# A change to a kernel

A Trainium2 kernel in Tile. Each change is traced through the code before it is run; then its result is given, and at the end why.

## The inputs

From the reference program:

~~~python
D_MODEL = 1024
BATCH = 1
SEQ = 1024
DEPTH = 1
DEC_BATCH = 1
DEC_SEQ = 64
PAST_LEN = 512
CHUNK = 64
Q_BLOCK = 128
SB_HEADS = 8
SB_HEAD_DIM = 64
SB_WIDTH = SB_HEADS * SB_HEAD_DIM
ML_HEADS = 4
ML_HEAD_DIM = 128
ML_WIDTH = ML_HEADS * ML_HEAD_DIM
CONV_W = 4
D_FF = -(-8 * D_MODEL // (3 * 256)) * 256
EPS = 1e-6
IN_SPLITS = (SB_WIDTH, SB_WIDTH, SB_WIDTH,
             2 * ML_WIDTH,
             ML_WIDTH, ML_WIDTH,
             ML_HEADS, ML_HEADS,
             D_MODEL, D_MODEL)
IN_WIDTH = 3 * SB_WIDTH + 4 * ML_WIDTH + 2 * ML_HEADS + 2 * D_MODEL
kernel_name = 'stickbreak_mlstm_parallel_adaln_stream_step'
_drawn_inputs = setup_inputs
def setup_inputs(seed: int = 0) -> dict:
    key = jax.random.key(seed)
    ks = iter(jax.random.split(key, 40))
    f32 = jnp.float32
    def nrm(shape, scale):
        return jax.random.normal(next(ks), shape, f32) * scale
    def gain(shape):
        return 1.0 + nrm(shape, 0.02)
    b_if = jnp.concatenate([nrm((DEPTH, ML_HEADS), 0.1),
                            jnp.linspace(3.0, 6.0, ML_HEADS, dtype=f32)[None, :] + nrm((DEPTH, ML_HEADS), 0.1)], axis=-1)
    return {
        'x_prompt': nrm((BATCH, SEQ, D_MODEL), 1.0),
        'x_sample': nrm((DEC_BATCH, DEC_SEQ, D_MODEL), 1.0),
        'c_prompt': nrm((BATCH, D_MODEL), 1.0),
        'c_sample': nrm((DEC_BATCH, D_MODEL), 1.0),
        'cache_sb_k': nrm((DEPTH, DEC_BATCH, PAST_LEN, SB_HEADS, SB_HEAD_DIM), 1.0),
        'cache_sb_v': nrm((DEPTH, DEC_BATCH, PAST_LEN, SB_HEADS, SB_HEAD_DIM), 1.0),
        'state_mlstm_C': nrm((DEPTH, DEC_BATCH, ML_HEADS, ML_HEAD_DIM, ML_HEAD_DIM), 0.3),
        'state_mlstm_n': nrm((DEPTH, DEC_BATCH, ML_HEADS, ML_HEAD_DIM), 0.3),
        'state_mlstm_m': nrm((DEPTH, DEC_BATCH, ML_HEADS), 1.0),
        'state_conv': nrm((DEPTH, DEC_BATCH, CONV_W - 1, 2 * ML_WIDTH), 1.0),
        'norm1_g': gain((DEPTH, D_MODEL)),
        'norm2_g': gain((DEPTH, D_MODEL)),
        'w_ada': nrm((DEPTH, D_MODEL, 6 * D_MODEL), 0.5 * D_MODEL ** -0.5),
        'b_ada': nrm((DEPTH, 6 * D_MODEL), 0.02),
        'w_in': nrm((DEPTH, D_MODEL, IN_WIDTH), D_MODEL ** -0.5),
        'b_if': b_if,
        'w_conv': nrm((DEPTH, CONV_W, 2 * ML_WIDTH), CONV_W ** -0.5),
        'b_conv': nrm((DEPTH, 2 * ML_WIDTH), 0.02),
        'ml_norm_g': gain((DEPTH, ML_WIDTH)),
        'w_a': nrm((DEPTH, SB_WIDTH, D_MODEL), SB_WIDTH ** -0.5),
        'w_b': nrm((DEPTH, ML_WIDTH, D_MODEL), ML_WIDTH ** -0.5),
        'w_out': nrm((DEPTH, D_MODEL, D_MODEL), D_MODEL ** -0.5),
        'w_ff_gate': nrm((DEPTH, D_MODEL, D_FF), D_MODEL ** -0.5),
        'w_ff_up': nrm((DEPTH, D_MODEL, D_FF), D_MODEL ** -0.5),
        'w_ff_down': nrm((DEPTH, D_FF, D_MODEL), D_FF ** -0.5),
        'final_g': gain((D_MODEL,)),
    }
def setup_inputs(seed=0):
    import zlib
    import numpy as np
    out = dict(_drawn_inputs(seed))
    spreads = {}
    factors = {'cache_sb_k': 6.349,
     'cache_sb_v': 3.602,
     'norm2_g': 8.0,
     'ml_norm_g': 27.449,
     'final_g': 7.764}
    for name, (base, spread) in spreads.items():
        noise = np.random.default_rng([zlib.crc32(name.encode()), seed]).standard_normal(out[name].shape)
        drawn = base * np.exp(spread * noise) if base else spread * noise
        out[name] = __import__('jax').numpy.asarray(drawn.astype(out[name].dtype))
    for name, factor in factors.items():
        out[name] = (out[name] * factor).astype(out[name].dtype)
    return out
~~~

## The kernel

This version passes the check below. Parts that the changes do not touch are left out, as marked.

~~~python
from contextlib import ExitStack
import concourse.bass as bass
import concourse.tile as tile
from concourse import mybir
from concourse.masks import make_identity
from concourse._compat import with_exitstack
F32 = mybir.dt.float32
F32R = mybir.dt.float32r
AF = mybir.ActivationFunctionType
ALU = mybir.AluOpType
AX = mybir.AxisListType
P = 128
NS = 64
NP = 1024
T = NS + NP
D = 1024
KB = 8
# ... lines 18 to 21 left out
FFB = 22
NF = 10
HT = T // 2
QT = T // 4
XW = 3 + NS + 3 + NP
CW = XW - 3
SIZES = dict(xn=T, xt=D, xj=D, x=XW, acc=CW, sg=9 * P, vf=T, vx=9 * 129, og=T, W=9 * P, hn=9 * 129, nat=9 * P, vst=9 * P,
             qs=T, kh=T, kl=T, vs=8 * P, craw=512, be=1024, re=1025, ya=T)
@with_exitstack
def trunk(ctx, tc, a, o, dbg=None, stop=None):
# ... lines 32 to 34 left out
    wp = ctx.enter_context(tc.tile_pool(name="wp", bufs=3))
    up = ctx.enter_context(tc.tile_pool(name="up", bufs=16, side="right"))
    dram = ctx.enter_context(tc.tile_pool(name="scr", bufs=1, space=bass.MemoryType.DRAM))
# ... lines 38 to 41 left out
    def hi_pool(out, in_):
        nc.gpsimd.tensor_scalar(out, in_, 1.0, 0.0, ALU.mult, ALU.add)
# ... lines 44 to 47 left out
    def w_unit(fills, name):
        raw = wp.tile([P, KB, P], F32, tag="wr", name=f"wr_{name}")
        for dst, src in fills(raw):
            nc.sync.dma_start(dst, src)
# ... lines 52 to 56 left out
    def cols(w, c0, n=P):
        return w[:, c0 : c0 + n].rearrange("(kb p) n -> p kb n", p=P)
    def mm3(ps, wh, wl, xh, xl, first, last):
        nc.tensor.matmul(ps, wh, xh, start=first, stop=False)
        nc.tensor.matmul(ps, wh, xl, start=False, stop=False)
        nc.tensor.matmul(ps, wl, xh, start=False, stop=last)
    def rsqrt_cols(pool, out, v, n, tag):
# ... lines 64 to 68 left out
        nc.vector.tensor_scalar(s, s, -0.5, 1.5, ALU.mult, ALU.add)
# ... lines 70 to 79 left out
    nc.gpsimd.affine_select(out=tri, in_=ones, compare_op=ALU.is_ge, fill=0.0, base=0,
                            pattern=[[1, P]], channel_multiplier=-1)
    amask = const.tile([P, P], F32, name="amask")
    nc.gpsimd.affine_select(out=amask, in_=ones, compare_op=ALU.is_ge, fill=0.0, base=-1,
                            pattern=[[-1, P]], channel_multiplier=1)
    nc.vector.tensor_scalar(amask, amask, -1.0, 1e30, ALU.add, ALU.mult)
# ... lines 86 to 89 left out
    nc.vector.tensor_scalar(mmask, tri, -1.0, 1e30, ALU.add, ALU.mult)
# ... lines 91 to 98 left out
    def rows(ap):
        return ap.rearrange("a (b p) -> (a b) p", p=P)
    def c1col(i):
        return c1T[:, i : i + 1]
    w_conv = lambda j, b: c1col(j * 8 + b)
    b_conv = lambda b: c1col(32 + b)
    n1g = lambda b: c1col(40 + b)
    n2g = lambda b: c1col(48 + b)
    b_ada = lambda i: c1col(80 + i)
    mlg = lambda h: c2T[:, h : 1 + h]
    fgc = lambda m: c2T[:, 8 + m : 9 + m]
    wif_raw = const.tile([P, KB, 8], F32, name="wif_raw")
    wif = const.tile([P, KB, 2, 8], F32R, name="wif")
    bif = const.tile([P, 8], F32, name="bif")
    ya_d = dram.tile([3, P, T], F32, name="ya_d")
    yb_d = dram.tile([4, P, T], F32, name="yb_d")
    ga_d = dram.tile([KB, P, T], F32, name="ga_d")
    gb_d = dram.tile([KB, P, T], F32, name="gb_d")
    pb_d = dram.tile([KB, P, T], F32, name="pb_d")
    nm_d = dram.tile([36, P], F32, name="nm_d")
    KH = D // 2
    NFC = NF * P
    HC = NFC // 2
    wsum_d = {x: dram.tile([KH, 2, HC + 1], F32, name=f"wsum{x}_d") for x in (1, 2, 3, 4)}
    def wpart(w, half, c):
# ... lines 124 to 156 stand in the diff
        n = 1
        for d in shape[1:]:
            n *= d
        t = cur["sb"].tile([P, SIZES[tag]], dtype, tag=tag, name=name, bufs=bufs)
        v = t[: shape[0], :n]
        if len(shape) == 3:
            v = v.rearrange("p (x y) -> p x y", y=shape[2])
        return v
    def bank(tag, name, bufs=2):
        return cur["ps"].tile([P, 512], F32, tag=tag, name=name, bufs=bufs)
    cur = {}
    def open_phase(name):
        st = ExitStack()
        cur["sb"] = st.enter_context(tc.tile_pool(name=f"sb_{name}", bufs=1, reuse_waits="tile"))
        cur["ps"] = st.enter_context(tc.tile_pool(name=f"ps_{name}", bufs=1, space=PSUM, reuse_waits="tile"))
        return st
    px = ExitStack()
    xpool = px.enter_context(tc.tile_pool(name="xpool", bufs=2))
    C_s = xpool.tile([P, 4, 129], F32, tag="C_s", name="C_s", bufs=1)
    p0 = open_phase("start")
    def ada_blocks(blocks, tag, nb, load):
        n = len(blocks)
        i0, step = blocks[0], blocks[-1] - blocks[0]
        ps = bank(tag, f"ps_ada{i0}", nb)
        for b, i in enumerate(blocks):
# ... lines 182 to 191 left out
        dst = mod[:, i0 : i0 + step + 1, :]
        bias = c1T[:, 80 + i0 : 81 + i0 + step]
        if n == 2:
            dst, bias = dst[:, ::step, :], bias[:, ::step]
        nc.vector.tensor_reduce(
            dst, ps[:, 256 : 256 + n * P].rearrange("p (b g c) -> p b c g", b=n, c=32)[:, :, 0:2, :], axis=AX.X, op=ALU.add)
        nc.vector.tensor_add(dst, dst, bias[:, :, None].to_broadcast([P, n, 2]))
    xts = [up.tile([P, T], F32, tag="u", name=f"xt{j}")[: TILES[j][1], 0:D] for j in range(9)]
    uh, ul = [], []
    for k in range(KB):
        uh.append(up.tile([P, T], F32R, tag="u", name=f"uh{k}"))
        ul.append(up.tile([P, T], F32R, tag="u", name=f"ul{k}"))
    def ada_pair(kb):
        ada_blocks((kb, 8 + kb), "s0", 2, lambda i: small([P, KB, P], f"wada{i}", "wa", bufs=10))
        nc.vector.tensor_scalar(A1[:, kb, :], mod[:, 8 + kb, :], 1.0, n1g(kb), ALU.add, ALU.mult)
    warm = small([P, 2], "warm", "warm", bufs=1)
    nc.scalar.activation(warm[:, 0:1], ones[:, 0:1], AF.Sigmoid)
    c0 = small([16, P], "c0", "c0", bufs=1)
    nc.sync.dma_start(c0[0:8, :], rows(a["c_prompt"]))
    nc.sync.dma_start(c0[8:16, :], rows(a["c_sample"]))
    for j in range(9):
        nc.sync.dma_start(xts[j], x_s if j == 0 else x_p[(j - 1) * P : j * P, :])
    c1 = small([P, P], "c1", "c1", bufs=1)
    nc.sync.dma_start(c1[0:32, :], rows(a["w_conv"][0]))
    nc.sync.dma_start(c1[32:40, :], rows(a["b_conv"]))
    nc.sync.dma_start(c1[40:48, :], rows(a["norm1_g"]))
    nc.sync.dma_start(c1[48:56, :], rows(a["norm2_g"]))
    nc.sync.dma_start(c1[56:80, :], rows(a["state_conv"][0, 0]))
    nc.sync.dma_start(c1[80:128, :], rows(a["b_ada"]))
    sg = small([16, P], "c_sig", "c_sig")
    nc.scalar.activation(sg, c0, AF.Sigmoid)
    nc.scalar.activation(warm[0:16, 1:2], sg[:, 0:1], AF.Sqrt)
    nc.vector.tensor_mul(c0, c0, sg)
    psc = bank("s0", "ps_c0")
    nc.tensor.transpose(psc[:, 0:16], c0, ident[0:16, 0:16])
# ... lines 227 to 229 left out
    def norm_x(c):
# ... lines 231 to 233 left out
        for i, j in enumerate(CTILES[c]):
            L = TILES[j][1]
            junk = small([P, D], f"xj{j}", "xj", bufs=1)
            nc.scalar.activation(junk[:L], xts[j], AF.Square, accum_out=ss[:L, i : i + 1])
        v = small([P, 3], f"xv{c}", "xv")
        nc.vector.tensor_scalar(v, ss, 1.0 / D, EPS, ALU.mult, ALU.add)
# ... lines 240 to 242 left out
        for i, j in enumerate(CTILES[c]):
            L = TILES[j][1]
# ... lines 245 to 265 left out
    class Pair:
        pass
    pairs = [Pair() for _ in range(4)]
    heads = [Pair() for _ in range(4)]
    qk_d = dram.tile([4, 2, 2, P, T], F32, name="qk_d")
    v_d = dram.tile([4, 2, P, 9, P], F32, name="v_d")
# ... lines 272 to 288 left out
    def unit(name, fills, evac, alloc=None):
        wh, wl = w_unit(fills, name)
        if alloc:
            alloc()
        for c, (s, e) in enumerate(CHUNKS):
# ... lines 294 to 297 left out
            yield
    def w_cols(c0):
        return lambda raw: [(raw, cols(w_in, c0))]
# ... lines 301 to 303 left out
    def to_natural(srcT, dst, name, nb=2):
        for c in range(3):
# ... lines 306 to 309 left out
            if c == 0:
                nc.scalar.copy(dst[:64, 0, :], ps[:64, 0:P])
                nc.scalar.copy(dst[:, 1:3, :], ps[:, P : 3 * P].rearrange("p (x y) -> p x y", y=P))
            else:
                nc.scalar.copy(dst[:, 3 * c : 3 * c + 3, :], ps[:, : 3 * P].rearrange("p (x y) -> p x y", y=P))
    def store_nat(nat, outp, outs, c0):
        nc.sync.dma_start(outs[:, c0 : c0 + P], nat[:64, 0, :])
        nc.sync.dma_start(outp[:, c0 : c0 + P].rearrange("(c t) d -> t c d", t=P), nat[:, 1:9, :])
    def stick(zps, n, mask, name, scale=0.125):
# ... lines 319 to 324 left out
        for ps, c0, w in reversed(zps):
            nc.scalar.activation(rest[:, c0 : c0 + w], ps, AF.Sigmoid, scale=-scale)
            nc.scalar.activation(beta[:, c0 : c0 + w], ps, AF.Sigmoid, scale=scale)
# ... lines 328 to 338 left out
    def k_post(p):
# ... lines 340 to 342 left out
        yield
    def v_post(p):
# ... lines 345 to 347 left out
        for i in range(2):
            vst = slot([P, 9, P], f"vst{p}_{i}", "vst", 1, F32R)
            for r, c in ((slice(0, 64), slice(0, 1)), (slice(0, P), slice(1, 9))):
# ... lines 351 to 355 left out
        yield
    def load_head(p, i):
        r = slice(64 * i, 64 * i + 64)
# ... lines 359 to 362 left out
        for half in range(2):
            o_ = slice(64 * half, 64 * half + 64)
# ... lines 365 to 369 left out
    def attention(p):
        c0 = p * P
        hd = [load_head(p, i) for i in range(2)]
        vx = small([P, 5, 2, P], f"vx{p}", "vx", F32R, bufs=1)
        def load_cache(src, name):
            craw = slot([P, 512], f"{name}{p}", "craw", 1)
            nc.sync.dma_start(craw.rearrange("p (c d) -> p c d", d=P), src[:, c0 : c0 + P].rearrange("(c t) d -> t c d", t=P))
# ... lines 377 to 383 left out
        def sample():
# ... lines 385 to 408 left out
            yield
# ... lines 410 to 428 left out
            for i in range(2):
                r = slice(64 * i, 64 * i + 64)
# ... lines 431 to 436 left out
            yield
        for i in range(2):
            qs, kh, kl, vs = hd[i]
            for m in range(4):
                avs = []
                for t in (2 * m, 2 * m + 1):
# ... lines 443 to 445 left out
                    for k0 in range(0, n, 512):
                        w = min(512, n - k0)
                        z = bank("z", f"z{p}_{i}_{t}_{k0}")
                        nc.tensor.matmul(z[:, :w], q, kh[:, NS + k0 : NS + k0 + w], start=True, stop=False)
                        nc.tensor.matmul(z[:, :w], q, kl[:, NS + k0 : NS + k0 + w], start=False, stop=True)
                        zps.append((z[:, :w], k0, w))
                    avs.append(stick(zps, n, amask, f"{p}_{i}_{t}"))
                    yield
# ... lines 454 to 473 left out
                qc = slice(NS + 256 * m, NS + 256 * (m + 1))
# ... lines 475 to 477 left out
                if p == 3 and i == 1:
                    qc = slice(0 if m == 0 else NS + 256 * m, NS + 256 * (m + 1))
                    hi_act(yh[3][:, qc], ya[:, qc])
                    lo_dve(yl[3][:, qc], ya[:, qc], yh[3][:, qc])
                yield
            if i == 0:
                yield from sample()
# ... lines 485 to 494 left out
    def gates_if():
        pre = slot([16, T], "ifr", "vf", 2)
        for c, (s, e) in enumerate(CHUNKS):
# ... lines 498 to 502 left out
            yield
        ps = bank("m", "ps_ift")
# ... lines 505 to 511 left out
        for r, c in ((slice(0, 64), slice(0, 1)), (slice(0, P), slice(1, 9))):
# ... lines 513 to 515 left out
            for dst, k in ((icol, 0), (x, 4)):
                nc.vector.tensor_add(dst[r, c], g[r, c, k : k + 4], bif[r, None, k : k + 4].to_broadcast([r.stop, n, 4]))
        yield
        t = small([P, 9, 4], "g_t", "g1", bufs=1)
# ... lines 520 to 530 left out
        for k in (13.0, 11.0, 9.0, 7.0, 5.0, 3.0):
            nc.vector.scalar_tensor_tensor(q, q, 1.0 / k, d, ALU.add, ALU.mult)
        nc.vector.scalar_tensor_tensor(q, q, 1.0, sq, ALU.add, ALU.mult)
        nc.vector.tensor_scalar_min(x, x, 0.0)
        nc.vector.scalar_tensor_tensor(x, q, -2.0, x, ALU.mult, ALU.add)
        nc.vector.memset(x[64:128, 0, :], 0.0)
        yield
        ps = bank("m", "ps_b")
# ... lines 539 to 541 left out
        ps = bank("m", "ps_bl")
# ... lines 543 to 546 left out
        ps = bank("m", "ps_at")
# ... lines 548 to 555 left out
        ps = bank("m", "ps_am")
# ... lines 557 to 565 left out
        for h in range(4):
            nc.vector.tensor_tensor_scan(mn[:, 1:9, h], amr[:, 1:9, h], bl[:, 1:9, h], 0.0, ALU.max, ALU.add)
# ... lines 568 to 570 left out
        ps = bank("m", "ps_mcb")
        nc.tensor.matmul(ps[:, 0:36], ones[0:1, :], fl(mc), start=True, stop=True)
        nc.vector.tensor_copy(fl(mcb), ps[:, 0:36])
        ps = bank("m", "ps_mcc")
# ... lines 575 to 579 left out
        ps = bank("m", "ps_nm")
# ... lines 581 to 585 left out
        yield
# ... lines 587 to 607 left out
    def conv(h, w):
# ... lines 609 to 613 left out
        for j in (1, 2, 3):
            nc.vector.scalar_tensor_tensor(acc, x[:, j : j + CW], w_conv(j, b), acc, ALU.mult, ALU.add)
# ... lines 616 to 627 left out
    def mlstm(h):
        st = heads[h]
        qT, kT = conv(h, 0), conv(h, 1)
        yield
# ... lines 632 to 643 left out
        for c, (_, L) in enumerate(TILES):
# ... lines 645 to 650 left out
        yield
        for c, (_, L) in enumerate(TILES):
# ... lines 653 to 675 left out
            else:
                nc.vector.scalar_tensor_tensor(Cn, C, dc[:, c : c + 1], pn[:, 320:449], ALU.mult, ALU.add)
# ... lines 678 to 687 left out
            yield
# ... lines 689 to 697 left out
        nc.vector.tensor_reduce(mx, sq, axis=AX.X, op=ALU.add)
        nc.vector.tensor_scalar(mx, mx, 1.0 / P, EPS, ALU.mult, ALU.add)
        rsqrt_cols(cur["sb"], rd, mx, 9, "h")
        nc.vector.tensor_mul(hm, hm, rd[:, :, None].to_broadcast([P, 9, P]))
        yield
        yb = slot([P, T], f"yb{h}", "sg", 2)
        for c in range(3):
# ... lines 705 to 707 left out
            for tt in CTILES[c]:
                L = TILES[tt][1]
# ... lines 710 to 713 left out
        yield
    def w_cols(c0):
        return lambda raw: [(raw, cols(w_in, c0))]
    def gate_unit(b, c0, dst, name):
        def fin(ps, s, e):
            t = small([P, 384], f"gt_{name}{b}_{s}", "gt", bufs=cur["gt"])
            nc.scalar.activation(t[:, : e - s], ps[:, : e - s], AF.Sigmoid)
            nc.sync.dma_start(dst[b][:, s:e], t[:, : e - s])
        return unit(f"{name}{b}", w_cols(c0 + b * P), fin)
    def in_unit(name, c0, i, evac, alloc):
        return unit(name, w_cols(c0), lambda ps, s, e: evac(*i, ps, s, e), lambda: alloc(*i))
# ... lines 725 to 733 left out
    def ada_unit(i):
        ada_blocks((i,), "d", cur["d"], lambda i: wp.tile([P, KB, P], F32, tag="wr", name=f"wada{i}"))
        if 32 <= i < 40:
            b = i - 32
            nc.vector.tensor_scalar(A2[:, b, :], mod[:, i, :], 1.0, n2g(b), ALU.add, ALU.mult)
        yield
    def chain(gens):
        for g in gens:
            yield from g
    def run(consumer, dense, nsteps, nd):
        n = 0.0
        done = False
        if nd == 0:
            for _ in consumer:
                pass
            done = True
        for _ in dense:
# ... lines 751 to 754 left out
        for _ in consumer:
            pass
# ... lines 757 to 760 left out
    nc.tensor.transpose(psc[:, 0:P], c1, ident)
# ... lines 762 to 783 left out
    c2 = small([16, P], "c2", "c0", bufs=1)
# ... lines 785 to 796 left out
        ps = bank("t", f"ps_c0{h}", 3)
# ... lines 798 to 800 left out
    for u in [gates_if()] + ml_units(0)[2:]:
        for _ in u:
            pass
    sums = [(x, k, c) for x, k in ((1, 0), (3, 0), (1, 1), (2, 0), (2, 1), (3, 1), (4, 0), (4, 1)) for c in range(2)]
    for h in range(4):
# ... lines 806 to 814 left out
        for i, g in enumerate([q_, k_, kp, v_, vp] + m_):
            dense.append(g)
            if i < len(said) and said[i] and sums:
                dense.append(sum_step(*sums.pop(0), said[i]))
        run(mlstm(h), chain(dense), 14, 23 if h < 3 else 17)
    ps = bank("t", "ps_cvo", 3)
# ... lines 821 to 837 left out
    def y_tiles(b):
        yh[b] = up.tile([P, T], F32R, tag="u", name=f"yh{b}")
        yl[b] = up.tile([P, T], F32R, tag="u", name=f"yl{b}")
    def load_y(bs):
        raw = {}
        for b in bs:
            raw[b] = up.tile([P, T], F32, tag="u", name=f"yr{b}")
# ... lines 845 to 850 left out
    def wide_unit(w, r0, nb, q, name):
        ws = w_unit(lambda raw: [(raw.rearrange("p (k b) n -> p k (b n)", b=2)[:, :nb, :],
                                  w[r0 : r0 + nb * P, q * 256 : (q + 1) * 256].rearrange("(k p) n -> p k n", p=P))], name)
        return [x.rearrange("p (k b) n -> p k b n", b=2) for x in ws]
    def branch_b():
        for m in range(KB):
            if m % 2 == 0:
                wh, wl = wb0 if m == 0 else wide_unit(w_b, 0, 4, m // 2, f"wb{m}")
            for c, (s, e) in enumerate(CHUNKS):
# ... lines 860 to 869 left out
                yield
    gi, ai = 2, 2
    for p, (ng, na) in enumerate(((5, 6), (5, 8), (4, 8))):
        gs, ads = gates[gi : gi + ng], ada_left[ai : ai + na]
        gi, ai = gi + ng, ai + na
        fill = []
        for i in range(na):
            fill += gs[i : i + 1] + ads[i * na // ng : (i + 1) * na // ng]
        run(attention(p), chain(fill), 27, 0)
# ... lines 879 to 888 left out
    npl = ctx.enter_context(tc.tile_pool(name="npl", bufs=2, reuse_waits="tile"))
# ... lines 890 to 894 left out
    mp = m1.enter_context(tc.tile_pool(name="mp", bufs=32, reuse_waits="tile"))
    def mtile(name, dtype=F32R):
        return mp.tile([P, HT], dtype, tag="m", name=name)
# ... lines 898 to 900 left out
    for m in range(KB):
        if m % 2 == 0:
            wh, wl = wide_unit(w_a, 0, 4, m // 2, f"wa{m}")
        for c, (s, e) in enumerate(CHUNKS):
# ... lines 905 to 915 left out
            for lo, hi in ([(s, HT), (HT, e)] if s < HT < e else [(s, e)]):
                h = lo // HT
                src, r = gts[0][:, lo - s : hi - s], slice(lo - HT * h, hi - HT * h)
# ... lines 919 to 921 left out
    x1_d = dram.tile([KB, P, T], F32, name="x1_d")
    x1t = {}
    for h in range(2):
        for jp in range(2):
            for i in range(2):
                x1t[h, jp, i] = up.tile([P, T], F32, tag="u", name=f"x1_{h}_{jp}_{i}").rearrange("p (j t) -> p j t", j=2)
    acc = npl.tile([P, T], F32, tag="acc", name="acc", bufs=1)
    def x1v(m, s, e):
        h = s // HT
        return x1t[h, m % 4 // 2, m // 4][:, m % 2, s - HT * h : e - HT * h]
# ... lines 932 to 935 left out
    def wo_weights(m):
        xs = npl.tile([NS, P], F32, tag="dg", name=f"xs{m}", bufs=3)
        nc.sync.dma_start(xs, x_s[:, m * P : (m + 1) * P])
        xr = up.tile([P, T], F32, tag="u", name=f"xr{m}")[:, : 8 * P].rearrange("p (c d) -> p c d", d=P)
        nc.sync.dma_start(xr, x_p[:, m * P : (m + 1) * P].rearrange("(c t) d -> t c d", t=P))
        return w_unit(lambda raw: [(raw, cols(w_out, m * P))], f"wo{m}"), [xs] + [xr[:, j, :] for j in range(8)]
    def residual(m, c, xr):
# ... lines 943 to 945 left out
        for tt in CTILES[c]:
            L = TILES[tt][1]
            nc.tensor.transpose(pst[:, off : off + L], xr[tt], ident[:L, :L])
            off += L
        for lo, hi in ([(s, HT), (HT, e)] if s < HT < e else [(s, e)]):
            nc.scalar.copy(x1v(m, lo, hi), pst[:, lo - s : hi - s])
    def wo_mm(m, q, ws):
        (wh, wl), h, r = ws, q // 2, slice(QT * (q % 2), QT * (q % 2 + 1))
        ps = dbank(f"ps_wo{m}_{q}")
        for kb in range(KB):
            mm3(ps[:, :QT], wh[:, kb, :], wl[:, kb, :], mh[kb][h][:, r], ml[kb][h][:, r], kb == 0, kb == KB - 1)
        return ps
    def wo_evac(m, q, ps, first, last):
        s, e = QT * q, QT * (q + 1)
        for lo, hi, g in by_group(s, e):
            x = x1v(m, lo, hi)
            nc.vector.scalar_tensor_tensor(x, ps[:, lo - s : hi - s], mod[:, 16 + m, g : g + 1], x, ALU.mult, ALU.add)
        x = x1v(m, s, e)
# ... lines 964 to 966 left out
        sq = npl.tile([P, QT], F32, tag="sq2", name=f"sq{m}_{q}", bufs=4)
# ... lines 968 to 971 left out
    def wo_half(m, h, ws, first, last, after, xr=None):
        ps = []
        if xr:
            ps = [wo_mm(m, 2 * h + i, ws) for i in range(2)]
# ... lines 976 to 978 left out
        for i in range(2):
            sq.append(wo_evac(m, 2 * h + i, ps[i] if xr else wo_mm(m, 2 * h + i, ws), first, last))
            if i == 1:
                nc.sync.dma_start(x1_d[m][:, HT * h : HT * (h + 1)], x1v(m, HT * h, HT * (h + 1)))
            after(i)
        return sq
    def rstd(accs, c, name):
        pss = sbank(f"ps_ss{name}")
        v = npl.tile([P, 3], F32, tag="v2", name=f"v{name}")
# ... lines 988 to 990 left out
        for j, tt in enumerate(CTILES[c]):
            L = TILES[tt][1]
# ... lines 993 to 995 left out
        if c == 0:
            nc.vector.tensor_scalar(v[:64, 0:1], pss[:64, 0:1], 1.0 / D, EPS, ALU.mult, ALU.add)
            nc.vector.tensor_scalar(v[:, 1:3], pss[:, 1:3], 1.0 / D, EPS, ALU.mult, ALU.add)
        else:
            nc.vector.tensor_scalar(v, pss[:, 0:3], 1.0 / D, EPS, ALU.mult, ALU.add)
        r = npl.tile([P, 3], F32, tag="r2", name=f"r{name}", bufs=3)
        rsqrt_cols(npl, r, v, 3, "2")
        return r
    def rstd_rows(h, sq, rr, new_bank):
        pss = new_bank(f"ps_ss{h}")
        nt = -(-QT // P)
        v = npl.tile([P, 2 * nt], F32, tag="v6", name=f"v6{h}", bufs=1)
        nc.vector.memset(v, 1.0)
        cuts = [(i, j, P * j, min(P, QT - P * j)) for i in range(2) for j in range(nt)]
        for i, j, t0, L in cuts:
            xs = [acc[:, QT * (2 * h + i) : QT * (2 * h + i + 1)], sq[i]]
# ... lines 1012 to 1014 left out
        for i in range(2):
            nc.vector.tensor_scalar(v[:, nt * i : nt * i + nt - 1], pss[:, nt * i : nt * i + nt - 1], 1.0 / D, EPS, ALU.mult, ALU.add)
            L = QT - P * (nt - 1)
            j = nt * (i + 1) - 1
            nc.vector.tensor_scalar(v[:L, j : j + 1], pss[:L, j : j + 1], 1.0 / D, EPS, ALU.mult, ALU.add)
        r = npl.tile([P, 2 * nt], F32, tag="r6", name=f"r6{h}", bufs=1)
        rsqrt_cols(npl, r, v, 2 * nt, "6")
        yield
        for i in range(2):
            row = new_bank(f"ps_rr{h}_{i}")[:, :QT]
# ... lines 1025 to 1028 left out
            nc.scalar.copy(rr[:, i, :], row)
        yield
# ... lines 1031 to 1035 left out
    def modulate2(h, jp, r):
        x = [x1t[h, jp, i] for i in range(2)]
        rr = r.rearrange("p i t -> p (i t)")
        for i in range(2):
            nc.vector.tensor_mul(x[i], x[i], rr[:, None, :].to_broadcast([P, 2, HT]))
            for jj in range(2):
                kb = 2 * jp + jj + 4 * i
                for lo, hi, g in (by_group(0, HT) if h == 0 else [(0, HT, 0)]):
                    nc.scalar.activation(x[i][:, jj, lo:hi], x[i][:, jj, lo:hi], AF.Identity,
                                         bias=mod[:, 24 + kb, g : g + 1], scale=A2[:, kb, g : g + 1])
            yield
        b11, b12, b21, b22 = x[0][:, :, :QT], x[0][:, :, QT:], x[1][:, :, :QT], x[1][:, :, QT:]
        split(h, jp, 1, b11)
        nc.vector.tensor_sub(b11, b11, b12)
        yield
        t2 = npl.tile([P, HT], F32, tag="t2", name=f"t2_{h}_{jp}", bufs=1).rearrange("p (j t) -> p j t", j=2)
        nc.vector.tensor_add(t2, b22, b11)
        split(h, jp, 5, b11)
        yield
        nc.vector.tensor_sub(b11, t2, b21)
        split(h, jp, 6, t2)
        yield
        nc.vector.tensor_sub(b12, b22, b12)
        split(h, jp, 7, b12)
        yield
        for p, src in ((2, b21), (3, b22), (4, b11)):
            split(h, jp, p, src)
            yield
    def op_tiles(h, p, wide):
        res = []
        for x in "hl":
            if wide:
                t = up.tile([P, T], F32R, tag="u", name=f"b{p}{x}_{h}").rearrange("p (i j t) -> p i j t", i=2, j=2)
                res.append([t[:, 0], t[:, 1]])
            else:
                res.append([mtile(f"b{p}{x}_{h}_{i}").rearrange("p (j t) -> p j t", j=2) for i in range(2)])
        ops[h, p] = res
    def step(gen):
        next(gen, None)
    order = (1, 6, 5, 7, 2, 3, 4)
    kept = {}
    for m in range(KB):
        kept[m], xr = wo_weights(m)
        sqs = wo_half(m, 0, kept[m], m == 0, m == KB - 1, lambda i: None, xr)
    for p in order:
        op_tiles(0, p, order.index(p) < 4)
    rows2 = [npl.tile([P, HT], F32, tag="rr", name=f"rr{h}", bufs=1).rearrange("p (i t) -> p i t", i=2) for h in range(2)]
    todo = chain([rstd_rows(0, sqs, rows2[0], sbank), modulate2(0, 0, rows2[0]), modulate2(0, 1, rows2[0])])
    def some(i):
        step(todo)
        if i == 1:
            step(todo)
    again = (7, 6, 5, 0, 1, 2, 3, 4)
    for m in again:
        ws = kept[m]
        if m < 5:
            raw = wp.tile([P, KB, P], F32, tag="wr", name=f"wr_wp{m}")
            nc.sync.dma_start(raw, cols(w_out, m * P))
            ws = [wp.tile([P, KB, P], F32R, tag=t, name=f"{t}_wp{m}") for t in ("wh", "wl")]
# ... lines 1095 to 1102 stand in the diff
        op_tiles(1, p, order.index(p) >= 5)
    banks.close()
    gst = ExitStack()
    gp = gst.enter_context(tc.tile_pool(name="gp", bufs=1, reuse_waits="tile"))
    gb = gst.enter_context(tc.tile_pool(name="gb", bufs=8, space=PSUM, reuse_waits="tile"))
    h_d = dram.tile([FFB, P, T], F32, name="h_d")
    tb_d = dram.tile([FP, P, T], F32, name="tb_d")
    tc_d = dram.tile([FP, P, T], F32, name="tc_d")
    def tq(tag, name):
        return gp.tile([P, QT], F32, tag=tag, name=name, bufs=1)
    def load_pair(i):
        def half(w, r):
            return w[r * KH : (r + 1) * KH, i * P : (i + 1) * P].rearrange("(k p) n -> p k n", p=P)
        def summed(x):
            c, o_ = divmod(i * P, HC)
            return wsum_d[x][:, c, o_ : o_ + P].rearrange("(k p) n -> p k n", p=P)
        res = {}
        if i >= NF:
            raws = []
            for w, nm in ((w_g, "g"), (w_u, "u")):
                raw = wp.tile([P, KB, P], F32, tag="wr", name=f"wr_{nm}{i}")
                nc.sync.dma_start(raw, cols(w, i * P))
                raws.append(raw)
            res[1], res[2], res[0], res[4] = raws[0][:, 0:4], raws[0][:, 4:8], raws[1][:, 0:4], raws[1][:, 4:8]
            return res
        src = {1: half(w_g, 0), 6: summed(2), 5: summed(1), 7: summed(3), 2: half(w_g, 1), 3: summed(4), 4: half(w_u, 1)}
        for k in range(4):
            if k < 3:
                raw = wp.tile([P, KB, P], F32, tag="wr", name=f"wr_{k}_{i}")
            else:
                raw = gp.tile([P, 4, P], F32, tag="S1", name=f"wr_{k}_{i}", bufs=1)
# ... lines 1134 to 1137 left out
    S = {}
    def weight_op(i, p, raw):
        def new(tag):
            return gp.tile([P, 4, P], F32, tag=tag, name=f"{tag}_{i}", bufs=1)
        if i < NF or p in (1, 2, 4):
            src = raw[p]
        elif p == 6:
            S[1], S[2] = new("S1"), new("S2")
            nc.gpsimd.tensor_add(S[1], raw[0], raw[4])
            nc.gpsimd.tensor_add(S[2], S[1], raw[1])
            src = S[2]
        elif p == 5:
            src = S[1]
        elif p == 7:
            src = new("S3")
            nc.gpsimd.tensor_add(src, raw[1], raw[0])
        else:
            src = new("S3")
            nc.gpsimd.tensor_add(src, raw[2], S[2])
        k = order.index(p)
        if k < 6:
            w = wp.tile([P, KB, P], F32R, tag="wh" if k < 3 else "wl", name=f"w{p}_{i}")
        else:
            w = npl.tile([P, T], F32R, tag="acc", name=f"w{p}_{i}", bufs=1)[:, : KB * P].rearrange("p (k n) -> p k n", n=P)
        w = w.rearrange("p (x j) n -> p x j n", x=2)
# ... lines 1163 to 1170 stand in the diff
        t = {}
        def evac(p):
            if p == 1:
                t["p1"] = tq("p1", f"p1_{i}_{h}")
                nc.scalar.copy(t["p1"], ba)
            elif p == 6:
                t["u2"] = tq("u2", f"u2_{i}_{h}")
                nc.vector.tensor_sub(t["u2"], t["p1"], bb)
            elif p == 5:
                nc.vector.tensor_add(h1, bc, t["u2"])
            elif p == 7:
                nc.vector.tensor_add(h1, bd, h1)
            elif p == 2:
# ... lines 1184 to 1190 stand in the diff
            else:
# ... lines 1192 to 1199 stand in the diff
                for k, (a, b) in enumerate(((0, oh), (0, ol), (1, oh))):
# ... lines 1201 to 1219 stand in the diff
    def dn_operand(p, k, raw):
        src, r = {1: (h_d[2 * k], 0), 2: (h_d[2 * k + 1], 0), 3: (h_d[2 * k + 1], 1), 5: (tb_d[k], 0),
                  7: (tb_d[k], 1), 4: (tc_d[k], 0), 6: (tc_d[k], 1)}[p]
        raw = raw.rearrange("p (h t) -> p h t", h=2)
        oh, ol = (x.rearrange("p (h t) -> p h t", h=2) for x in
                  (lambda t: (t[:, :HT], t[:, HT:]))(up.tile([P, T], F32R, tag="u", name=f"o{p}_{k}")))
        nc.sync.dma_start(raw, quarters(src)[:, :, r])
        hi_act(oh, raw)
        lo_dve(ol, raw, oh)
        dn[p, k] = oh, ol
    dn_order = {p: list(range(FP)) for p in order}
    dn_order[1] = list(range(NF // 2, FP)) + list(range(NF // 2))
    def early_operands():
        for k in dn_order[1]:
            dn_operand(1, k, mtile(f"hr{k}", F32))
            yield
    jobs = [(i, (0,)) for i in range(NF)] + [(i, (0, 1)) for i in range(NF, FFB)] + [(i, (1,)) for i in range(NF)]
    raw = load_pair(0)
# ... lines 1238 to 1244 stand in the diff
        if k == FFB:
            todo = early_operands()
        def hook(p, last):
            if last and raw:
# ... lines 1249 to 1270 stand in the diff
    fp = ctx.enter_context(tc.tile_pool(name="fp5", bufs=8, reuse_waits="tile"))
    def pbank(mp, name):
        return pd.tile([P, 512], F32, tag="de"[mp], name=name, bufs=4)
    nc.vector.tensor_scalar_mul(mod[:, 44:48, :], mod[:, 44:48, :], -1.0)
    x1 = [fp.tile([P, T], F32, tag="x", name=f"x1f_{m}", bufs=8) for m in range(KB)]
    xq = [quarters(x) for x in x1]
    us = [fp.tile([P, HT], F32, tag="us", name=f"us{m}", bufs=4).rearrange("p (h t) -> p h t", h=2) for m in range(4)]
    acc2 = npl.tile([P, T], F32, tag="acc", name="acc2", bufs=1)
    accq = quarters(acc2)
    last_sq = {}
    def gain(m, g):
        return mod[:, 40 + m, g : g + 1]
    def add_x1(m, h, r, src):
        if h is None:
            nc.vector.scalar_tensor_tensor(xq[m][:, :, r], src, gain(m, 0), xq[m][:, :, r], ALU.mult, ALU.add)
            return
        x = xq[m][:, h, r]
        for lo, hi, g in (by_group(0, QT) if h == r == 0 else [(0, QT, 0)]):
            nc.vector.scalar_tensor_tensor(x[:, lo:hi], src[:, lo:hi], gain(m, g), x[:, lo:hi], ALU.mult, ALU.add)
    def norm_step(m, r, h=None):
        hs = slice(0, 2) if h is None else slice(h, h + 1)
        x, a = xq[m][:, hs, r], accq[:, hs, r]
        if m == 0:
            nc.scalar.activation(a, x, AF.Square)
        else:
            sq = fp.tile([P, HT], F32, tag="sq", name=f"ysq{m}_{r}_{h}", bufs=3).rearrange("p (h t) -> p h t", h=2)[:, hs]
            nc.scalar.activation(sq, x, AF.Square)
            if m == KB - 1 and h == 1:
                last_sq[2] = sq[:, 0]
            else:
# ... lines 1301 to 1306 stand in the diff
            nc.vector.tensor_sub(us[m][:, h], us[m][:, h], ps)
            if h:
                add_x1(m, None, 1, us[m])
                add_x1(m + 4, None, 1, us[m])
                for i in range(2):
                    add_x1(m + 4, i, 0, us[m][:, i])
        else:
            m_, r = {2: (m, 0), 5: (m + 4, 1), 3: (m, 1), 7: (m + 4, 1), 4: (m + 4, 0)}[p]
            add_x1(m_, h, r, ps)
            if p == 4:
                norm_step(m_, r, h)
            elif p != 5 and h:
                norm_step(m_, r)
    def runs(ks):
        res = []
        for k in ks:
            if res and res[-1][-1] == k - 1:
                res[-1].append(k)
            else:
# ... lines 1326 to 1345 stand in the diff
        lo_dve(wl[:, :n], raw[:, :n], wh[:, :n])
        return [x.rearrange("p (k b) n -> p k b n", b=2) for x in (wh, wl)]
    def dn_raw(name):
        return fp.tile([P, HT], F32, tag="hr", name=name, bufs=8)
    banks5 = {}
    def dn_mm(p, mp, mi, h, w, j, k):
# ... lines 1352 to 1358 stand in the diff
        s = QT * q
        pieces = [(0, NS), (NS, P), (NS + P, QT - NS - P)] if q == 0 else [(s, P), (s + P, P), (s + 2 * P, QT - 2 * P)]
        xs = [acc2[:, s : s + QT]] + ([last_sq[q]] if q in last_sq else [])
        pss = pbank(tag, f"ps_ss{q}")
        v = npl.tile([P, 3], F32, tag="v2", name=f"v{q}")
        nc.vector.memset(v, 1.0)
        for j, (t0, L) in enumerate(pieces):
            for i, x in enumerate(xs):
                nc.tensor.matmul(pss[:L, j : j + 1], x[:, t0 - s : t0 - s + L], ones[:, 0:1], start=i == 0, stop=i == len(xs) - 1)
        for j, (t0, L) in enumerate(pieces):
            nc.vector.tensor_scalar(v[:L, j : j + 1], pss[:L, j : j + 1], 1.0 / D, EPS, ALU.mult, ALU.add)
        r = npl.tile([P, 3], F32, tag="r2", name=f"r{q}", bufs=3)
        rsqrt_cols(npl, r, v, 3, "2")
        for j, (t0, L) in enumerate(pieces):
            y = fp.tile([P, D], F32, tag="y", name=f"y{t0}", bufs=3)
            for half in range(2):
                ps = pbank(tag, f"ps_y{t0}_{half}")
                for k in range(4):
                    nc.tensor.transpose(ps[:L, k * P : (k + 1) * P], x1[4 * half + k][:, t0 : t0 + L], ident)
                dst = y[:L, 512 * half : 512 * half + 512]
                if half:
                    nc.scalar.activation(dst, ps[:L, :], AF.Copy, scale=r[:L, j : j + 1])
# ... lines 1381 to 1387 stand in the diff
        coming = [] if p == 4 else [(dn_seq[x + 1], k) for k in dn_order[dn_seq[x + 1]]]
        def prepare(n):
            for p_, k in coming[:n]:
                dn_operand(p_, k, dn_raw(f"hr{p_}_{k}"))
# ... lines 1392 to 1401 stand in the diff
            if p < 4 or p > 4:
                for ks_ in groups:
                    w = dn_weights(p, mp, ks_)
                    for j, k in enumerate(ks_):
                        for mi in range(2):
                            for h in range(2):
                                dn_mm(p, mp, mi, h, w, j, k)
                        if mp:
                            prepare(1)
                for mi in range(2):
                    for h in range(2):
                        evac(p, 2 * mp + mi, h, banks5[mp, mi, h])
            else:
                ws = [dn_weights(p, mp, ks_) for ks_ in groups]
                for h in range(2):
                    for mis in ((0, 1),) if (mp, h) != (1, 1) else ((0,), (1,)):
                        for w, ks_ in zip(ws, groups):
                            for j, k in enumerate(ks_):
                                for mi in mis:
                                    dn_mm(p, mp, mi, h, w, j, k)
                        for mi in mis:
                            evac(p, 2 * mp + mi, h, banks5[mp, mi, h])
                    if mp == 0 and h == 1:
                        finish(1, 0)
                    elif mp and h == 0:
# ... lines 1427 to 1457 left out
~~~

## The check

Each version is built for the chip and then run in the instruction-level simulator with its race detector on. The run must end, and the outputs must be finite and agree with the reference within bounds. A version can fail by a data race, a semaphore race, a deadlock, NaN or inf, wrong values, a read of memory that it has not written, or a refusal by the build. The simulator fills memory that was never written with NaN and refuses most reads of bytes that still belong to an earlier tile. Tile gives a tile its slot at its first write; tiles of one tag take their slots in the order in which the code first writes them, while other ready work may be reordered; a deadlock over slots is found when the kernel is built.

## Change 1, to the kernel above

~~~diff
--- before.py
+++ after.py
@@ -124,33 +124,18 @@
         return w[half * KH : (half + 1) * KH, c * HC : (c + 1) * HC + 1]
     sum_parts = {1: ((w_u, 0), (w_u, 1)), 2: ((w_g, 0), 1), 3: ((w_u, 0), (w_g, 0)), 4: ((w_g, 1), 2)}
     def sum_step(x, k, c, when):
+        nc.sync.dma_start(wsum_d[x][0:1, c, HC : HC + 1], when())
         src = sum_parts[x][k]
         src = wsum_d[src][:, c, :] if isinstance(src, int) else wpart(*src, c)
-        tied_sum(wsum_d[x][:, c, :], wsum_d[x][0:1, c, HC : HC + 1], src, k, when())
+        if k:
+            nc.gpsimd.dma_start(wsum_d[x][:, c, :], src, accum_op=ALU.add)
+        else:
+            nc.gpsimd.dma_start(wsum_d[x][:, c, :], src)
         return
         yield
-    def tied_sum(dst, edge, src, add, when):
-        nc.sync.dma_start(edge, when)
-        if add:
-            nc.gpsimd.dma_start(dst, src, accum_op=ALU.add)
-        else:
-            nc.gpsimd.dma_start(dst, src)
     FP = FFB // 2
     w4 = w_d.rearrange("(k two p) n -> two k p n", two=2, p=P)
-    dsum_d = {x: dram.tile([FP, P, 2, 257], F32, name=f"dsum{x}_d") for x in (1, 2, 3, 4)}
-    dsum_parts = {1: ((0, 512), (1, 512)), 2: ((0, 0), 1), 3: ((0, 0), (0, 512)), 4: ((1, 0), 2)}
-    dsum_todo = [(x, k, c) for x in (1, 2, 3, 4) for k in range(2) for c in range(2)]
-    def dsum_step(when):
-        if dsum_todo:
-            x, k, c = dsum_todo.pop(0)
-            src = dsum_parts[x][k]
-            if isinstance(src, int):
-                src = dsum_d[src][:, :, c, :]
-            else:
-                c0 = src[1] + 255 * c
-                src = w4[src[0], :, :, c0 : c0 + 257]
-            e = 0 if c else 256
-            tied_sum(dsum_d[x][:, :, c, :], dsum_d[x][0, 0:1, c, e : e + 1], src, k, when)
+    dsum_d = {p: dram.tile([2, 3, P, D], F32, name=f"dsum{p}_d") for p in (5, 6)}
     def small(shape, name, tag, dtype=F32, bufs=2, pool=None):
         return (pool or cur["sb"]).tile(shape, dtype, tag=tag, name=name, bufs=bufs)
     def slot(shape, name, tag, bufs=1, dtype=F32):
@@ -1095,8 +1080,6 @@
             hi_act(ws[0], raw)
             lo_pool(ws[1], raw, ws[0])
         sqs = wo_half(m, 1, ws, m == again[0], m == again[-1], some)
-        if m in again[1::2]:
-            dsum_step(x1v(m, HT, T)[0:1, 0:1])
     for _ in todo:
         pass
     for p in order:
@@ -1163,8 +1146,8 @@
         hi_act(w[:, 0], src)
         lo_dve(w[:, 1], src, w[:, 0])
         return w
-    def gate_up(i, h, ws, after):
-        hst = gp.tile([P, HT], F32, tag="hst", name=f"hst{i}_{h}", bufs=2)
+    def gate_up(i, h, ws, after, job):
+        hst = product_tile(i, h, job)
         h0, h1 = hst[:, :QT], hst[:, QT:]
         ba, bb, bc, bd = (gb.tile([P, 512], F32, tag="g", name=f"ps_{x}{i}_{h}", bufs=8)[:, :QT] for x in ("ga", "gb", "gc", "gd"))
         bank_of = {1: ba, 2: ba, 6: bb, 5: bc, 3: bc, 7: bd, 4: bd}
@@ -1184,7 +1167,7 @@
                 t["g0"] = tq("g0", f"g0_{i}_{h}")
                 nc.scalar.activation(t["g0"], ba, AF.Silu)
             elif p == 3:
-                t["g1"] = tq("g1", f"g1_{i}_{h}")
+                t["g1"] = tq("p1", f"g1_{i}_{h}")
                 nc.vector.tensor_add(t["g1"], bc, t["u2"])
                 nc.scalar.activation(t["g1"], t["g1"], AF.Silu)
                 nc.vector.scalar_tensor_tensor(h1, h1, -1.0, t["g1"], ALU.mult, ALU.mult)
@@ -1192,8 +1175,6 @@
                 nc.vector.tensor_add(h0, bd, t["u2"])
                 nc.vector.scalar_tensor_tensor(h0, h0, -1.0, t["g0"], ALU.mult, ALU.mult)
                 nc.sync.dma_start(h_d[i][:, HT * h : HT * (h + 1)], hst)
-                if h == 0 and i >= NF:
-                    dsum_step(hst[0:1, 0:1])
         for p in order:
             w, (oh, ol), ps = ws[p], ops[h, p], bank_of[p]
             for j in range(4):
@@ -1201,19 +1182,45 @@
                     nc.tensor.matmul(ps, w[:, a, j, :], b[j // 2][:, j % 2, :], start=p in (1, 6, 5, 7) and j == 0 and k == 0,
                                      stop=j == 3 and k == 2, skip_group_check=True)
             evac(p)
+            if job >= NF and i % 2:
+                pair_sums(i, h, hst, p)
             after(p)
-    def t_job(j, h):
-        r = slice(HT * h, HT * (h + 1))
-        b, c = (npl.tile([P, HT], F32, tag=t, name=f"f{t}{j}_{h}", bufs=1) for t in ("rr", "t2"))
-        nc.sync.dma_start(b, h_d[2 * j][:, r])
-        nc.sync.dma_start(c, h_d[2 * j + 1][:, r])
+    held = {}
+    def product_tile(i, h, job):
+        if job < NF or i % 2:
+            return gp.tile([P, HT], F32, tag="hst", name=f"hst{i}_{h}", bufs=2)
+        held[h] = npl.tile([P, HT], F32, tag="rr" if (h if job < FFB else i // 2 % 2) else "t2", name=f"hst{i}_{h}", bufs=1)
+        return held[h]
+    def pair_sums(i, h, hst, p):
+        b, r = held[h], slice(HT * h, HT * (h + 1))
+        b0, b1, c0, c1 = b[:, :QT], b[:, QT:], hst[:, :QT], hst[:, QT:]
+        if p == 7:
+            nc.vector.tensor_sub(b0, b0, b1)
+        elif p == 3:
+            nc.vector.tensor_sub(b1, c1, b1)
+            nc.sync.dma_start(tb_d[i // 2][:, r], b)
+            held["t2"] = npl.tile([P, QT], F32, tag="sq2", name=f"T2_{i}_{h}", bufs=4)
+            nc.vector.tensor_add(held["t2"], c1, b0)
+            nc.sync.dma_start(tc_d[i // 2][:, HT * h + QT : HT * (h + 1)], held["t2"])
+        elif p == 4:
+            t4 = npl.tile([P, QT], F32, tag="sq2", name=f"T4_{i}_{h}", bufs=4)
+            nc.vector.tensor_sub(t4, held["t2"], c0)
+            nc.sync.dma_start(tc_d[i // 2][:, HT * h : HT * h + QT], t4)
+    def first_sums():
+        t = up.tile([P, T], F32, tag="u", name="tj")
+        b, c = t[:, :HT], t[:, HT:]
         b0, b1, c0, c1 = b[:, :QT], b[:, QT:], c[:, :QT], c[:, QT:]
-        nc.vector.tensor_sub(b0, b0, b1)
-        nc.vector.tensor_sub(b1, c1, b1)
-        nc.vector.tensor_add(c1, c1, b0)
-        nc.vector.tensor_sub(c0, c1, c0)
-        nc.sync.dma_start(tb_d[j][:, r], b)
-        nc.sync.dma_start(tc_d[j][:, r], c)
+        for j in range(NF // 2):
+            nc.sync.dma_start(b, h_d[2 * j][:, :HT])
+            nc.sync.dma_start(c, h_d[2 * j + 1][:, :HT])
+            yield
+            nc.vector.tensor_sub(b0, b0, b1)
+            nc.vector.tensor_sub(b1, c1, b1)
+            nc.vector.tensor_add(c1, c1, b0)
+            nc.vector.tensor_sub(c0, c1, c0)
+            nc.sync.dma_start(tb_d[j][:, :HT], b)
+            nc.sync.dma_start(tc_d[j][:, :HT], c)
+            yield
     dn = {}
     def quarters(ap):
         return ap.rearrange("p (h r t) -> p h r t", h=2, r=2)
@@ -1238,7 +1245,7 @@
     ws = {p: weight_op(0, p, raw) for p in order}
     def gbank(name):
         return gb.tile([P, 512], F32, tag="g", name=name, bufs=8)
-    sums_todo = [(j, 0) for j in range(NF // 2)]
+    early_sums = first_sums()
     todo = chain([rstd_rows(1, sqs, rows2[1], gbank), modulate2(1, 0, rows2[1]), modulate2(1, 1, rows2[1])])
     for k, (i, halves) in enumerate(jobs):
         nxt, nxt_i = {}, jobs[k + 1][0] if k + 1 < len(jobs) else None
@@ -1249,22 +1256,20 @@
                 nxt[p] = weight_op(nxt_i, p, raw)
             if (k < NF and p in (6, 2)) or (k >= FFB and p == 5) or (k == FFB and p == 6):
                 step(todo)
-            if k >= NF and p == 2 and sums_todo:
-                t_job(*sums_todo.pop(0))
+            if NF <= k < FFB and p == 6:
+                step(early_sums)
         for h in halves:
             if h == halves[-1]:
                 raw = load_pair(nxt_i) if nxt_i is not None else None
-            gate_up(i, h, ws, lambda p: hook(p, h == halves[-1]))
-        if k >= NF and i % 2:
-            sums_todo += [(i // 2, h) for h in halves]
+            gate_up(i, h, ws, lambda p: hook(p, h == halves[-1]), k)
         ws = nxt
         if k == NF - 1:
             for _ in todo:
                 pass
     for _ in todo:
         pass
-    for x in sums_todo:
-        t_job(*x)
+    for _ in early_sums:
+        pass
     gst.close()
     m1.close()
     pd = ctx.enter_context(tc.tile_pool(name="pp5", bufs=4, space=PSUM, reuse_waits="tile"))
@@ -1301,6 +1306,8 @@
                 nc.vector.tensor_add(a, a, sq)
         nc.scalar.activation(x, x, AF.Copy, scale=fgc(m))
     def evac(p, m, h, ps):
+        if p == 5:
+            add_x1(m, h, 1, ps)
         if p == 1:
             nc.scalar.copy(us[m][:, h], ps)
         elif p == 6:
@@ -1326,20 +1333,25 @@
                 res.append([k])
         return res
     def dn_weights(p, mp, ks):
-        def fills(raw):
-            raw, x = raw.rearrange("p (k b) n -> p k (b n)", b=2), 0
+        def fill(raw, two, c0):
+            raw, x, c0 = raw.rearrange("p (k b) n -> p k (b n)", b=2), 0, c0 + 256 * mp
             for ks_ in runs(ks):
                 k0, k1 = ks_[0], ks_[-1] + 1
-                if p in (1, 2, 4):
-                    c0 = 256 * mp + (512 if p == 4 else 0)
-                    src = w4[int(p != 1), k0:k1, :, c0 : c0 + 256]
-                else:
-                    src = dsum_d[{6: 2, 5: 1, 3: 4, 7: 3}[p]][k0:k1, :, mp, mp : mp + 256]
-                yield raw[:, x : x + k1 - k0, :], src.rearrange("k p n -> p k n")
+                nc.sync.dma_start(raw[:, x : x + k1 - k0, :], w4[two, k0:k1, :, c0 : c0 + 256].rearrange("k p n -> p k n"))
                 x += k1 - k0
+        n = 2 * len(ks)
         raw = wp.tile([P, KB, P], F32, tag="wr", name=f"wr_d{p}_{mp}_{ks[0]}")
-        for dst, src in fills(raw):
-            nc.sync.dma_start(dst, src)
+        fill(raw, *{1: (0, 0), 2: (1, 0), 4: (1, 512), 5: (0, 512), 6: (0, 0), 7: (0, 512), 3: (1, 0)}[p])
+        if p not in (1, 2, 4):
+            more = fp.tile([P, D], F32, tag="y", name=f"wr2_d{p}_{mp}_{ks[0]}", bufs=3)
+            if p in (5, 7):
+                fill(more.rearrange("p (k n) -> p k n", n=P), *{5: (1, 512), 7: (0, 0)}[p])
+            else:
+                nc.sync.dma_start(more[:, : P * n], dsum_d[{6: 5, 3: 6}[p]][mp, ks[0] // 4][:, : P * n])
+            flat = raw.rearrange("p k n -> p (k n)")[:, : P * n]
+            nc.vector.tensor_add(flat, flat, more[:, : P * n])
+            if p in (5, 6):
+                nc.gpsimd.dma_start(dsum_d[p][mp, ks[0] // 4][:, : P * n], flat)
         wh, wl = (wp.tile([P, KB, P], F32R, tag=t, name=f"{t}_d{p}_{mp}_{ks[0]}") for t in ("wh", "wl"))
         n = 2 * len(ks)
         hi_act(wh[:, :n], raw[:, :n])
@@ -1352,7 +1364,7 @@
         (wh, wl), (oh, ol), ps = w, dn[p, k], banks5[mp, mi, h]
         ks = dn_order[p]
         for i, (a, b) in enumerate(((wh, oh), (wh, ol), (wl, oh))):
-            nc.tensor.matmul(ps, a[:, j, mi, :], b[:, h], start=p in (1, 6, 5, 7) and k == ks[0] and i == 0,
+            nc.tensor.matmul(ps, a[:, j, mi, :], b[:, h], start=p not in (2, 4) and k == ks[0] and i == 0,
                              stop=k == ks[-1] and i == 2, skip_group_check=True)
     y_p, y_s = o["y_prompt"][0], o["y_sample"][0]
     def finish(q, tag):
@@ -1381,7 +1393,7 @@
                 else:
                     nc.vector.tensor_scalar_mul(dst, ps[:L, :], r[:L, j : j + 1])
             nc.sync.dma_start(y_s if t0 < NS else y_p[t0 - NS : t0 - NS + L, :], y[:L])
-    dn_seq = (1, 2, 6, 5, 3, 7, 4)
+    dn_seq = (1, 2, 5, 6, 3, 7, 4)
     for x, p in enumerate(dn_seq):
         ks = dn_order[p]
         groups = [ks[0:4], ks[4:8], ks[8:]]
@@ -1392,10 +1404,10 @@
             del coming[:n]
         prepare(16 - FP)
         for mp in range(2):
-            if p == 1 and mp:
-                for m in range(KB):
+            if p == 2:
+                for m in (range(2), range(2, KB))[mp]:
                     nc.sync.dma_start(x1[m], x1_d[m])
-            if p in (1, 6, 5, 7):
+            if p not in (2, 4):
                 for h in range(2):
                     for mi in range(2):
                         banks5[mp, mi, h] = pbank(mp, f"ps_d{p}_{mp}_{mi}_{h}")[:, :QT]
~~~

### Trace

1. Hunks in order.
 - `sum_step`: `tied_sum` is inlined. `dsum_step` and the four old `dsum_d` tiles go. New `dsum_d` tiles for 5 and 6 are `[2, 3, P, D]` DRAM.
 - The `again` loop loses its `dsum_step` call.
 - `gate_up`: takes `job`; `hst` comes from `product_tile` (gp `hst`, or npl `rr`/`t2`); `g1` moves to tag `p1`; a `dsum_step` call goes.
 - `t_job` becomes `pair_sums` (npl `sq2`) and `first_sums` (one `up` slot, tag `u`).
 - Job loop: steps `early_sums` at p == 6 and passes `k`.
 - `evac`: p == 5 also adds to row block m.
 - `dn_weights`: sums in SBUF with `more` (fp tag `y`), kept in `dsum_d`.
 - `dn_mm`, `dn_seq`, banks and x1 loads: 5 comes before 6, p = 3 starts new banks, and x1 loads at p == 2.

2. `sum_step`. The `when()` value goes to `wsum_d[x][0:1, c, HC:HC+1]`, then the gpsimd copy or accumulate covers the same slice, as the removed helper did in the same order. `summed` reads `o_:o_+P` with o_ at most 512, so columns stop at 639 and column HC = 640 is never used as a weight. Closed.

3. Does every old `dsum_d` reader have a new source? The printed reader outside `dsum_step` was `dn_weights`, now rewritten. The printed callers of `dsum_step` (again loop, `gate_up`) are both removed. Closed for the printed lines.

4. Tag `p1` for `g1`. With bufs=1, does g1 overwrite a live p1? p1 is written at p = 1 and read by `tensor_sub(t["u2"], t["p1"], bb)` at p = 6. The branches 5, 7, 2, 3, 4 use u2, the banks, h0, h1 and g0. At p = 3 p1 is dead; g1 is last read by the h1 product, before the next call's p = 1. First writes alternate p1, g1, p1, so no cycle forms.

5. `product_tile` slots. k 0–9 is i 0–9 with half 0 (gp `hst`). k 10–21 is i 10–21 with both halves. k 22–31 is i 0–9 with half 1.
 - k = 10: h = 0 takes `t2`, h = 1 takes `rr`. Earlier holders are `rows2[1]` and modulate2's t2; `if k == NF - 1: for _ in todo` finishes their code before this.
 - k = 11: both halves use gp `hst` and read `held[0]`, `held[1]`. The next writers at k = 12 come after those reads.
 - k = 20/21 ends the pairs of j = 10. k = 22: i = 0 takes `t2`; i = 2 takes `rr`; `held[1]` is consumed by i + 1 each time.
 One slot each suffices. `held["t2"]` is a different key from 0 and 1.

6. Is `pair_sums` the same arithmetic, and is each operand ready? It runs after `evac(p)` for odd i. At p = 7, b0 -= b1: b is the complete even product, and its store to `h_d` must finish reading before b0 is changed, a write-after-read on a tracked tile. At p = 3, c1 is final since `evac(3)` wrote h1; b1 = c1 - b1, T2 = c1 + b0. At p = 4, c0 is final; t4 = T2 - c0. The removed job gave c1 + b0 and c1 - c0 in those quarters. tc is written at HT*h+QT.. for T2 and HT*h.. for t4: same places. c1 is not altered, so the `h_d` store at p = 4 still carries the true product.

7. `sq2` has 4 slots of QT. The two `sqs` tiles are read by `rstd_rows(1, ...)`, finished in code by k = 9. T2 and T4 appear from k = 11, two per half, T4 released by its store and T2 by its store and the `t4` subtraction. No shortage.

8. Coverage of `tb_d`/`tc_d`: `first_sums` does j 0–4 left half; jobs 23, 25 ... 31 do j 0–4 right half; jobs 11 ... 21 do j 5–10 both halves. All 11 are whole. `first_sums` reads `h_d[0..9][:, :HT]`, written in jobs 0–9, before its first step at k = 10.

9. Can `tj` get a `u` slot, or does it deadlock? Sixteen slots: ops[0] wide for 4 operands × 2 = 8, ops[1] wide for order index 5, 6 = 4, x1t[1] = 4. That is full during k < 10. At k = 10 modulate2(1, ·) is fully issued, so x1t[1]'s four become free; 12 + tj = 13. The hook steps twice per k: ten yields end in k 10–14, the eleventh step falls in k = 15. From k = 22, ops[0]'s 8 are free: 4 + 11 `o1_k` = 15, even 16 with tj. Fits.

10. Within `first_sums`, one tile serves five j. The loads of j+1 overwrite bytes that the stores of j read; Tile's access history orders this by completion semaphore, which matters because the Trainium skill's DMA page says DMAs through one engine are not ordered. The `yield` changes code position only.

11. Weight sums. p = 5: (0,512)+(1,512), as old sum 1. p = 6: (0,0)+saved 5, as old sum 2. p = 7: (0,512)+(0,0), old sum 3. p = 3: (1,0)+saved 6, old sum 4. Groups start at 0, 4, 8, so `ks[0] // 4` is 0, 1, 2; these p all use order 0..10, and p = 1's different order does not index `dsum_d`. The last group has 3 blocks, n = 6, 768 columns written and 768 read. mp is an index on both sides. `dn_seq` puts 5, 6, 3 in write-before-read order.

12. Legality: the gpsimd DMA copies F32 SBUF to F32 DRAM with no cast; the vector add has two SBUF inputs from partition 0, so one quadrant, and the Vector-engine hang of the Trainium skill does not apply. `flat` is written before the DMA and `hi_act` read it, and `wr` is reused only after the DMA ends.

13. `more` shares `y` (3 slots, same [P, D] shape) with `finish`. All `more` tiles are consumed by an add at once and belong to p 5, 6, 3, 7; `finish` is called in p = 4. No space growth and no cycle.

14. PSUM in phase 5. New banks and start for 1, 5, 6, 3, 7; 2 accumulates on 1, 4 on 7. Each bank holds one group of 272 columns, so a start clears only its own group, the zero region being the bank per the Trainium skill's PSUM page. `banks5` keys match in both conditions (`p not in (2, 4)`). Four banks per tag are refilled after the earlier evacuation.

15. Does x1 get the right terms? Before, 3 accumulated on 5 and (m,1) got 5+3. Now `evac(5)` adds ps to (m,1), then to (m+4,1) in the else branch, and 3 adds its own. (m,1): us, 5, 3. (m+4,1): us, 5, 7. (m+4,0): us, 7+4. `norm_step` for (m,1) comes at p = 3, after 5 and 6; for (m+4,1) at 7. No addition follows the scaling by fgc.

16. x1 loads: p = 2, mp = 0 loads m 0, 1, whose evacuation is m 0, 1; mp = 1 loads 2–7, needing 2, 3. At p = 5, m+4 = 4..7 are present. `evac(1)` writes only us. No unwritten read.

17. Forecast. Nothing found fails. The riskiest new access is the `dsum_d` round trip through DRAM, closed by `dsum_d[p][mp, ks[0] // 4][:, : P * n]` matching its reader in index, width and order, with Tile ordering the DMAs; next is `tj` in pool `up`, closed by the 13-of-16 count. Left-out lines remain the residual risk. A pass is expected.

Verdict before the run: it passes the check (chance of passing: 88 in 100).

### Result

The version passed the check. It also gave the right result on a Trainium2 chip.

## Why change 1 passed

A near version produced NaN or inf:

~~~text
NonfiniteError: tb_d_11499 has 34816 nan elements, 50%
~~~

From that version to this one:

~~~diff
--- before.py
+++ after.py
@@ -1147,6 +1147,6 @@
         lo_dve(w[:, 1], src, w[:, 0])
         return w
-    def gate_up(i, h, ws, after, k):
-        hst = product_tile(i, h, k)
+    def gate_up(i, h, ws, after, job):
+        hst = product_tile(i, h, job)
         h0, h1 = hst[:, :QT], hst[:, QT:]
         ba, bb, bc, bd = (gb.tile([P, 512], F32, tag="g", name=f"ps_{x}{i}_{h}", bufs=8)[:, :QT] for x in ("ga", "gb", "gc", "gd"))
@@ -1183,12 +1183,12 @@
                                      stop=j == 3 and k == 2, skip_group_check=True)
             evac(p)
-            if k >= NF and i % 2:
+            if job >= NF and i % 2:
                 pair_sums(i, h, hst, p)
             after(p)
     held = {}
-    def product_tile(i, h, k):
-        if k < NF or i % 2:
+    def product_tile(i, h, job):
+        if job < NF or i % 2:
             return gp.tile([P, HT], F32, tag="hst", name=f"hst{i}_{h}", bufs=2)
-        held[h] = npl.tile([P, HT], F32, tag="rr" if (i // 2 + h) % 2 else "t2", name=f"hst{i}_{h}", bufs=1)
+        held[h] = npl.tile([P, HT], F32, tag="rr" if (h if job < FFB else i // 2 % 2) else "t2", name=f"hst{i}_{h}", bufs=1)
         return held[h]
     def pair_sums(i, h, hst, p):
~~~

The easiest place to break is the guard that calls `pair_sums`. It sits in `gate_up` after `for k, (a, b) in enumerate(((0, oh), (0, ol), (1, oh))):`, which leaves the local `k` at 2. The near version named the job parameter `k`, so `if k >= NF and i % 2:` tested 2 >= 10 and never held. `product_tile` was called before that loop and still saw the right job number.

The message fits exactly. A `p == 5` operand reads one quarter position of both halves of `tb_d[k]`: 128 × 2 × 272 = 69,632 elements. `first_sums` writes the left halves for j 0–4; the right halves come only from `pair_sums`. So 128 × 272 = 34,816 elements of a block with j 0–4 are NaN, 50%. Blocks j 5–10 would be wholly unwritten; the block read is likely j = 0, first in order.

The passing version calls the parameter `job`, which no inner loop rebinds, so `if job >= NF and i % 2:` holds for jobs 11, 13, …, 31. The deciding rule is Python's rebinding of a local name, from the code. The second differing line, the `rr`/`t2` choice, does not explain unwritten bytes; its separate effect was not run.

The trace in hindsight. Step 8 decided it: all 11 blocks of `tb_d` and `tc_d` are covered by `first_sums` and `pair_sums`. But step 6's "It runs after `evac(p)` for odd i" took the guard as true without tracing the inner `k` loop that had defeated it in the near version, so the largest risk was closed only in effect. The recounts hold: 13 of 16 `u` slots, the eleventh `early_sums` step at k = 15, 768 columns in the last group. The result settles the doubts about slots and about the `dsum_d` round trip for the simulator run, and the chip gave the right result. Step 3 was limited to printed lines.

To carry over. When a job number is passed into a function whose inner loops reuse short names, check that no loop rebinds the parameter before the guard that tests it; a guard that never holds leaves its DRAM output unwritten.
